# A change to a kernel

A Trainium2 kernel in raw Bass. Each change is traced through the code before it is run; then its result is given, and at the end why.

## The inputs

From the reference program:

~~~python
D_MODEL = 1024
BATCH = 1
SEQ = 256
DEPTH = 1
MIX_WIDTH = D_MODEL
HYENA_WIDTH = MIX_WIDTH // 2
HYENA_ORDER = 2
HYENA_GROUPS = 8
SHORT_CONV_WIDTH = 3
FILTER_EMB_DIM = 33
FILTER_BANDS = (FILTER_EMB_DIM - 1) // 2
FILTER_HIDDEN = 64
DECAY_TARGET = 1e-2
FAST_DECAY_PCT = 0.3
SLOW_DECAY_PCT = 1.5
ATTN_WIDTH = MIX_WIDTH - HYENA_WIDTH
ATTN_HEADS = 4
ATTN_HEAD_DIM = ATTN_WIDTH // (2 * ATTN_HEADS)
Q_BLOCK = 128
HYENA_COLS = (HYENA_ORDER + 1) * HYENA_WIDTH
IN_COLS = HYENA_COLS + 3 * ATTN_WIDTH
N_EXPERTS = 16
EC_CAPACITY_FACTOR = 2
EXPERT_FF = 2816
NORM_EPS = 1e-6
DEPTH_2 = 2
D_FF = 2816
PLE_DIM = 256
CONV_WIDTH = 3
CONV_CH = 512
S5_CH = 512
S5_GROUP = 16
S5_GROUPS = S5_CH // S5_GROUP
S5_STATE = 64
AB_IN = 3 * CONV_CH + S5_CH
N_HEADS = 8
HEAD_DIM = 128
N_KV_HEADS = 2
IDX_HEADS = 8
IDX_DIM = 64
TOPK_MAX = 256
C_SIZES = (N_HEADS * HEAD_DIM, N_KV_HEADS * HEAD_DIM, N_KV_HEADS * HEAD_DIM,
           IDX_HEADS * IDX_DIM, IDX_DIM, IDX_HEADS)
def setup_inputs(seed=0):
    out = dict(first_inputs(seed))
    for name, value in second_inputs(seed + 1).items():
        if name != "x":
            out[name + "_2"] = value
    return out
def setup_inputs(seed=0):
    import zlib
    import numpy as np
    out = dict(_drawn_inputs(seed))
    spreads = {}
    factors = {'filt_freq': 2.883,
     'hyena_norm_g': 3.883,
     'lambda_k1': 3.225,
     'lambda_k2': 2.883,
     'subln_g': 4.519,
     'ffn_norm_g': 4.702,
     'final_norm_g': 8.278,
     's5_lam_re_2': 64.0,
     's5_lam_im_2': 64.0,
     's5_log_dt_2': 64.0,
     's5_b_re_2': 64.0,
     's5_b_im_2': 64.0,
     's5_c_re_2': 64.0,
     's5_c_im_2': 64.0,
     's5_b_glu_2': 64.0,
     's5_w_glu_2': 2.764}
    for name, (base, spread) in spreads.items():
        noise = np.random.default_rng([zlib.crc32(name.encode()), seed]).standard_normal(out[name].shape)
        drawn = base * np.exp(spread * noise) if base else spread * noise
        out[name] = jnp.asarray(drawn.astype(out[name].dtype))
    for name, factor in factors.items():
        out[name] = (out[name] * factor).astype(out[name].dtype)
    return out
~~~

## The kernel

This version passes the check below. Parts that the changes do not touch are left out, as marked.

~~~python
import math
from contextlib import ExitStack
import numpy as np
import concourse.bass as bass
from concourse import mybir
F32 = mybir.dt.float32
F32R = mybir.dt.float32r
I32 = mybir.dt.int32
ALU = mybir.AluOpType
ACT = mybir.ActivationFunctionType
AX = mybir.AxisListType.X
P = 128
S = 256
ST = S // P
D = 1024
DK = D // P
EPS = 1e-6
HY = 512
HC = HY // P
NORD = 2
NF = 2 * S
FM = NF // P
EMB, HID = 33, 64
HEADS, DH = 4, 64
LAM_INIT = 0.8 - 0.6 * math.exp(0.0)
NE, CAP, FF = 16, 32, 2816
# ... lines 27 to 29 left out
FT = FG // P
# ... lines 31 to 34 left out
DOWN_SLOTS = [(0, 3), (3, 3), (6, 3), (9, 3), (12, 3), (15, 3), (18, 2), (20, 2)]
# ... lines 36 to 38 left out
CC = 512
S5G, S5C, S5N = 32, 16, 64
QH, HD, KVH, IH, ID = 8, 128, 2, 8, 64
TOPK = 64
C_IN = QH * HD + 2 * KVH * HD + IH * ID + ID + IH
SLOT = 3072
SLOTS = 8
WIDE = 12
# ... lines 47 to 52 left out
for _n, _w in [("ident", P), ("ones", P), ("ones0", P), ("group_mean", P), ("mask_b", 2), ("mask_c", 2), ("seed1", P), ("seed2", P), ("slot_no", CAP),
               ("inv_freq", 24), ("attn_g", DK), ("conv_w", 36), ("conv_b", 12), ("skip", 8), ("hy_g", HC),
               ("subln_g", 1), ("ffn_g", DK), ("filt", 3), ("conv_w2", 12), ("s5_d", 4), ("b_glu", 4), ("ln_g", 6 * DK), ("ln_b", 6 * DK), ("misc", 40)]:
    FIX[_n] = (_at, _w)
    _at += _w
FIXED = _at
LOADED = FIX["misc"][0]
X0 = 1024 if FIXED <= 1024 else FIXED
HT0 = X0 + ST * D
# ... lines 62 to 69 stand in the diff
    def __init__(self, done):
        self.done, self.count = done, 0
    def on(self, engine):
        self.engine = engine
        return self
# ... lines 75 to 81 left out
        self.last = [-1] * WIDE
# ... lines 83 to 94 left out
        self.last[s] = n
# ... lines 96 to 99 left out
class Stage:
    def __init__(self, tensor, scalar, vector, gpsimd=None):
        self.tensor, self.scalar, self.vector = tensor, scalar, vector
        self.gpsimd = gpsimd or (lambda pool: None)
# ... lines 104 to 108 left out
def setup(nc, stack):
    k = Core()
    k.nc = nc
    base = -(-nc.sbuf_base // 32) * 32
# ... lines 113 to 115 left out
    k.arena = place("arena", at_arena, [P, ARENA], F32)
    k.work = place("work", at_work, [P, WORK], F32)
# ... lines 118 to 122 left out
    k.w_high = place("w_high", at_work + 6144, [P, HIGHS, DK, P], F32R)
# ... lines 124 to 126 left out
    k.c_high = place("c_high", at_work + 4096, [P, 2, SLOT], F32R)
    k.c_hT_high = place("c_hT_high", at_work + 10240, [P, DK, S], F32R)
    k.c_hT_low = place("c_hT_low", at_arena + R0 + C_HT_LOW, [P, DK, S], F32R)
    k.ps = stack.enter_context(nc.psum_tensor("ps", [P, 8, 512], F32))
    k.norms = 0
    k.h_splits = k.w_splits = 0
    made = {}
    def sem(name):
        if name not in made:
            made[name] = stack.enter_context(nc.semaphore(name))
        return made[name]
    k.sem = sem
    k.vector_order, k.pool_order = InOrder(sem("vector_order")), InOrder(sem("pool_order"))
    k.slot_ready = [k.sem(f"slot_ready{i}") for i in range(WIDE)]
    k.ready = lambda n: k.slot_ready[Ring.slot_of(n)]
    k.slot_freed = k.sem("slot_freed")
# ... lines 143 to 146 left out
    k.ident = fix(k, "ident")
# ... lines 148 to 151 left out
def slot(k, n, width=SLOT):
    s = Ring.slot_of(n)
    if s >= SLOTS:
        return k.work[:, (s - SLOTS) * SLOT:(s - SLOTS) * SLOT + width]
    return k.ring[:, s * SLOT:s * SLOT + width]
def area(core, at, width, /, **shape):
    return view(core.arena[:, R0 + at:R0 + at + width], **shape)
def work(core, at, width, /, **shape):
    return view(core.work[:, at:at + width], **shape)
# ... lines 161 to 169 left out
        for dst, src in pairs:
# ... lines 171 to 173 left out
    c1 = 6.28125
# ... lines 175 to 178 left out
    step(vector.scalar_tensor_tensor(out=out, in0=n, scalar=-c1, in1=angle, op0=ALU.mult, op1=ALU.add))
    step(vector.scalar_tensor_tensor(out=out, in0=n, scalar=-c2, in1=out, op0=ALU.mult, op1=ALU.add))
    step(vector.scalar_tensor_tensor(out=out, in0=n, scalar=-c3, in1=out, op0=ALU.mult, op1=ALU.add))
# ... lines 182 to 185 left out
def filters(k, x, fixed, dft, filt_tables, filt_w1, filt_w2, filt_w3, zT):
# ... lines 187 to 189 left out
    turned, sin_arg, sin_done = sem("turned"), sem("sin_arg"), sem("sin_done")
# ... lines 191 to 219 left out
        for dst, src in ((z_sb[0:EMB, :], zT), (w1[0:EMB, :], filt_w1[0]), (w2[0:HID, :], filt_w2[0]),
                         (w3[0:HID, :], filt_w3[0]), (tab, filt_tables), (dft_sb, dft)):
# ... lines 222 to 269 left out
        step = k.vector_order.on(dve)
# ... lines 271 to 280 left out
        for kk in range(DK):
# ... lines 282 to 317 left out
    return load, Stage(tensor, scalar, vector)
def projections(k):
    sem = k.sem
    column_done, convolved, copied = sem("column_done"), sem("convolved"), sem("copied")
    centre_put = sem("centre_put")
    k.h_splits, k.w_splits = DK, W_IN_TILES
    win_high, win_split, hT_high, hT_split = (sem(f"ffn_{s}") for s in ("w13_high", "w13_split", "h_high", "h_split"))
    u = work(k, 0, 3072, c=12)
    qk = work(k, 3072, 2048, c=8)
    v = work(k, 5120, 1024, t=ST)
    k.u, k.qk, k.v = u, qk, v
# ... lines 329 to 333 left out
    h_parts = (k.hT_high, k.hT_low)
# ... lines 335 to 358 left out
    def scalar(act):
        def high(c):
            if c % 3 == 0:
                act.wait_ge(k.ready(c // 3), 16)
            act.activation(k.w_high[:, c % HIGHS], raw(c), ACT.Copy).then_inc(win_high, 1)
        for kk in range(DK):
# ... lines 365 to 381 left out
        step = k.vector_order.on(dve)
# ... lines 383 to 385 left out
        for kk in range(DK):
# ... lines 387 to 415 left out
    tmp = area(k, 9216, 1024, c=HC)
    inverse = area(k, 7168, 1024, c=2 * HC)
# ... lines 418 to 457 left out
    def gpsimd(pool):
        for o in range(NORD):
            for h in range(2):
                prod = prods[h]
                pool.wait_ge(product_put, 8 * o + 4 * h + 4)
                if h == 0:
                    pool.tensor_tensor(Y[:, h, :], prod[:, 0, :], prod[:, 1, :], ALU.subtract).then_inc(mixed, 1)
                pool.tensor_tensor(Y[:, 2 + h, :], prod[:, 2, :], prod[:, 3, :], ALU.add).then_inc(mixed, 1)
# ... lines 466 to 476 left out
        step = k.vector_order.on(dve)
# ... lines 478 to 507 left out
def skewed(heads, first, second, third):
    for h in range(heads + 2):
        if h < heads:
            first(h)
        if h >= 2 and third:
            third(h - 2)
        if 1 <= h <= heads and second:
            second(h - 1)
# ... lines 516 to 518 left out
    score_read, score_put = sem("score_read"), sem("score_put")
    exp_done, lam_arg, lam_exp = sem("exp_done"), sem("lam_arg"), sem("lam_exp")
    a_put, a_turned, aT_put, o_done, o_put = sem("p_put"), sem("p_turned"), sem("pT_put"), sem("o_done"), sem("o_put")
# ... lines 522 to 535 left out
    scale = DH ** -0.5
    slopes = [float(np.float32(2.0 ** (-8.0 * (i + 1) / HEADS))) for i in range(HEADS)]
    def tensor(pe):
        def scores(h):
            if h >= 2:
                pe.wait_ge(score_read, 2 * (h - 1))
            for c in range(2):
                for t in range(ST):
                    last = pe.matmul(k.ps[:, 2 * (h % 2) + c, t * S:(t + 1) * S],
                                     k.qk[c * DH:(c + 1) * DH, h, t * P:(t + 1) * P],
                                     k.qk[c * DH:(c + 1) * DH, HEADS + h, :], start=True, stop=True)
                last.then_inc(score_done, 1)
# ... lines 548 to 598 left out
        step = k.vector_order.on(dve)
# ... lines 600 to 632 left out
        def turned(h):
            dve.wait_ge(a_turned, h + 1)
            dve.tensor_copy(aT[:, h % 2], k.ps[:, 4 + h % 2, :].rearrange("p (t s) -> p t s", t=ST)).then_inc(aT_put, 1)
# ... lines 636 to 644 left out
def mixer_out(k, first, mixT, seed=None):
# ... lines 646 to 678 left out
    left = area(k, 6592, 256)
# ... lines 680 to 694 left out
        for kk in range(DK):
# ... lines 696 to 709 left out
        for kk in range(DK):
# ... lines 711 to 731 left out
        for kk in range(DK):
# ... lines 733 to 736 left out
        step = k.vector_order.on(dve)
# ... lines 738 to 750 left out
        for kk in range(DK):
# ... lines 752 to 795 left out
    turned, hidT_put, hidT_rest_put, down_done, y_put = sem("ex_turned"), sem("hidT_put"), sem("hidT_rest_put"), sem("down_done"), sem("y_put")
# ... lines 797 to 831 left out
    def gpsimd(pool):
        with pool.Fori(0, NE) as e:
            pool.wait_ge(gate_up_done, e + 1)
            pool.tensor_copy(xe, k.xin[:, :, bass.ds(e * CAP, CAP)]).then_inc(x_ready, 1)
# ... lines 836 to 887 left out
    def vector(dve):
        dve.sem_inc(y_put, 1)
        with dve.Fori(0, NE // NG) as four:
            for i in range(NG):
                for half in range(2):
                    dve.wait_ge(silu_put, four * (2 * NG) + (2 * i + half + 1))
                    last = dve.tensor_tensor(hidden[:, half * FH:(half + 1) * FH], silu[:, half * FH:(half + 1) * FH],
                                             k.ps[:, 2 + half, 0:FH], ALU.mult)
                last.then_inc(hidden_put, 1)
                dve.wait_ge(turned, four * NG + (i + 1))
                dve.tensor_copy(hidT[:, 4, :], k.ps[:, 5, 0:P])
                dve.tensor_copy(hidT[0:FR, 5, :], k.ps[0:FR, 5, P:2 * P])
                dve.tensor_copy(hidT[FR:P, 5, 0:P - CAP], k.ps[FR:P, 5, 2 * P + CAP:3 * P]).then_inc(hidT_rest_put, 1)
                dve.wait_ge(down_done, four * NG + (i + 1))
                for g in range(NG):
                    last = dve.tensor_copy(k.Y[CAP * i:CAP * (i + 1), bass.ds(four, 1), g * 256:(g + 1) * 256]
                                           .rearrange("p q d -> p (q d)"), k.ps[32 * g:32 * g + CAP, 6, 0:256])
                last.then_inc(y_put, 1)
# ... lines 906 to 908 left out
        for half in range(2):
# ... lines 910 to 933 left out
    def vector(self, dve):
        self.copy(dve, lambda out, src: dve.tensor_copy(out, src), (0, 2))
# ... lines 936 to 942 left out
    turn = Turn(k)
# ... lines 944 to 951 left out
    def vector(dve):
        step = k.vector_order.on(dve)
        for t in range(ST):
            for half in range(2):
                dve.wait_ge(sum_done, 2 * t + half + 1)
                part = k.x[:, t, half * 512:(half + 1) * 512]
                step(dve.tensor_tensor(part, part, k.ps[:, 2 * t + half, :], ALU.add))
            step(dve.tensor_tensor_reduce(sq, k.x[:, t, :], k.x[:, t, :], 1.0, 0.0, ALU.mult, ALU.add, m[:, t:t + 1]))
        dve.tensor_scalar(m[:, 2:4], m[:, 0:2], 1.0 / D, EPS, ALU.mult, ALU.add).then_inc(ms_ready, 1)
        dve.wait_ge(root, 3)
        step(dve.reciprocal(m[:, 4:6], m[:, 2:4]))
        dve.wait_ge(g_loaded, 16)
        for t in range(ST):
            dve.scalar_tensor_tensor(out=k.x[:, t, :], in0=k.x[:, t, :], scalar=m[:, 4 + t:5 + t], in1=g,
                                     op0=ALU.mult, op1=ALU.mult).then_inc(turn.x_put, 2)
        turn.vector(dve)
    return Stage(tensor, scalar, vector)
class NormAndTurn:
    def __init__(self, k, sums_done, sums_before, factor):
        sem = k.sem
        self.k, self.sums_done, self.sums_before, self.factor = k, sums_done, sums_before, factor
# ... lines 973 to 976 left out
        self.turned = sem("ln_turned")
# ... lines 978 to 991 left out
        for t, half in banks:
# ... lines 993 to 1009 left out
    def vector(self, dve):
        k = self.k
        step = k.vector_order.on(dve)
# ... lines 1013 to 1019 left out
        def scale(t):
# ... lines 1021 to 1028 left out
        for half in range(2):
# ... lines 1030 to 1034 left out
        for kk in range(DK):
            pe.matmul(k.ps[:, 2 * t + kk // 4, (kk % 4) * P:(kk % 4 + 1) * P], k.hT[:, kk, t * P:(t + 1) * P], seed,
                      start=(kk % 4 == 0), stop=False, skip_group_check=True)
FC = FF // P
# ... lines 1039 to 1044 left out
def ffn(k, u, base):
    sem = k.sem
    (h_high, h_split, w13_high, w2_high, w13_split, w2_split, pair_done, silu_put, hidden_put,
     hidden_high, hidden_split, sums_done) = (
        sem(f"ffn_{s}") for s in ("h_high", "h_split", "w13_high", "w2_high", "w13_split", "w2_split", "pair_done", "silu_put", "hidden_put", "hidden_high", "hidden_split",
                                  "sums_done"))
    norm = NormAndTurn(k, sums_done, 2 * ST * u, 0.5)
    silu = area(k, 0, 2 * S, n=2)
    hidden = area(k, 2 * S, 2 * S, n=2)
    assert R0 + 3072 <= ARENA - PARTS
    before = FC * u
    h_before, w_before = k.h_splits, k.w_splits
    k.h_splits, k.w_splits = h_before + DK, w_before + 2 * FC
    TURNS = FC // SLOTS
    def landed(c, e):
        return e * 16 + k.use.mark[base + c]
    def raw(c, w):
        return slot(k, base + c)[:, w * D:(w + 1) * D].rearrange("p (k f) -> p k f", k=DK)
    def tensor(pe):
        residual(k, pe, fix(k, "seed2"))
        def pair(c, e=0):
            b = c % 2
            for w in range(2):
                pe.wait_ge(w13_split, e * (2 * SLOTS) + (w_before + 2 * c + w + 1))
# ... lines 1069 to 1099 left out
    def scalar(act):
# ... lines 1101 to 1119 left out
        for kk in range(DK):
# ... lines 1121 to 1130 left out
        for c in range(TURNS * SLOTS, FC):
            chunk(c)
        norm.scalar(act)
    def vector(dve):
        def pair_low(c, w, e=0):
            dve.wait_ge(w13_high, e * (2 * SLOTS) + (w_before + 2 * c + w + 1))
            dve.tensor_tensor(k.w13[:, c % 2, w, 1], raw(c, w), k.w13[:, c % 2, w, 0].bitcast(F32),
                              ALU.subtract).then_inc(w13_split, 1)
        def down_low(c, e=0):
            dve.wait_ge(w2_high, e * SLOTS + (before + c + 1))
            dve.tensor_tensor(k.w2[:, c % 2, 1], slot(k, base + c)[:, 2 * D:3 * D], k.w2[:, c % 2, 0].bitcast(F32),
                              ALU.subtract).then_inc(w2_split, 1)
        def chunk(c, e=0):
            dve.wait_ge(silu_put, e * SLOTS + (before + c + 1))
# ... lines 1145 to 1155 left out
        for kk in range(DK):
# ... lines 1157 to 1172 left out
def conv_s5(k, base, s5_params):
# ... lines 1174 to 1178 left out
    B = {"column_done": 22, "copied": 8, "sin_arg": 2, "sin_done": 2}
# ... lines 1180 to 1256 left out
    norm = NormAndTurn(k, out_done, 2 * ST, 1.0)
# ... lines 1258 to 1286 left out
        step = k.vector_order.on(dve)
# ... lines 1288 to 1296 left out
        step(dve.scalar_tensor_tensor(out=sm(5), in0=sm(4), scalar=-1.0, in1=sm(4), op0=ALU.mult, op1=ALU.max))
# ... lines 1298 to 1316 left out
        t1 = wide[:, 0:256].rearrange("p (i c) -> p i c", i=16)
        t2 = wide[:, 256:512].rearrange("p (i c) -> p i c", i=16)
# ... lines 1319 to 1327 left out
        for n, src in enumerate((t3, t4)):
# ... lines 1329 to 1416 left out
    def gpsimd(pool):
        def add(j):
            part = prods[j % 3]
            pool.wait_ge(q["v_parts"], 4 * j + 4)
            pool.tensor_tensor(part[:, 0], part[:, 0], part[:, 1], ALU.add).then_inc(q["v_put"], 1)
            pool.tensor_tensor(part[:, 2], part[:, 2], part[:, 3], ALU.subtract).then_inc(q["v_put"], 1)
        add(0)
        for j in range(8):
            if j < 7:
                add(j + 1)
            c, sn = phases(j)
            part = prods[j % 3]
            for n, phase in enumerate((sn, c)):
                pool.wait_ge(q["s_put_dve"], 2 * j + n + 1)
                pool.tensor_tensor(part[:, 2 * n], part[:, 2 * n], phase, ALU.mult).then_inc(q["s_put"], 1)
    return Stage(tensor, scalar, vector, gpsimd)
def ple(k, u, base, out=None):
    sem = k.sem
    proj_done, gate_done, sig_put, part_put, turned, x_put, stored = (
        sem(f"ple_{s}") for s in ("proj_done", "gate_done", "sig_put", "part_put", "turned", "x_put", "stored"))
    before = 2 * ST * u
    h_high, h_split, w_high, w_split = (sem(f"ffn_{s}") for s in ("h_high", "h_split", "w13_high", "w13_split"))
    h_before, w_before = k.h_splits, k.w_splits
    k.h_splits, k.w_splits = h_before + DK, w_before + DK
    low = k.w_low.rearrange("p c k f -> p c (k f)")
    w_parts = lambda kk: (k.gate_high[kk // 4][:, kk % 4], low[:, 3 * Ring.slot_of(base + kk // 3) + kk % 3])
    raw = lambda kk: slot(k, base + kk // 3)[:, (kk % 3) * D:(kk % 3 + 1) * D]
    sig = area(k, 1024, 2048, n=4)
    n_proj = base + 3
    p_sb = slot(k, n_proj)[:, 2 * D:2 * D + 2 * S].rearrange("p (k s) -> p k s", k=2)
    def tensor(pe):
# ... lines 1448 to 1455 left out
        for kk in range(DK):
# ... lines 1457 to 1466 left out
        for i in range(4):
# ... lines 1468 to 1471 left out
            for j in range(4):
                kk = 4 * half + j
                src = sig[:, i, j * P:(j + 1) * P] if out is None else k.hT[:, kk, t * P:(t + 1) * P]
# ... lines 1475 to 1478 left out
        for kk in range(DK):
# ... lines 1480 to 1492 left out
    def vector(dve):
        for kk in range(DK):
            dve.wait_ge(h_high, h_before + kk + 1)
            dve.tensor_tensor(k.hsplit[:, 1, kk, :], k.hT[:, kk, :], k.hsplit[:, 0, kk, :].bitcast(F32),
                              ALU.subtract).then_inc(h_split, 1)
            dve.wait_ge(w_high, w_before + kk + 1)
            dve.tensor_tensor(w_parts(kk)[1], raw(kk), w_parts(kk)[0].bitcast(F32), ALU.subtract).then_inc(w_split, 1)
        for i in range(4):
            dve.wait_ge(sig_put, before + i + 1)
            dve.wait_ge(proj_done, before + i + 1)
            dve.tensor_tensor(sig[:, i, :], sig[:, i, :], k.ps[:, 4 + i, :], ALU.mult).then_inc(part_put, 1)
        for i in range(4):
            t, half = i // 2, i % 2
            dve.wait_ge(turned, before + i + 1)
# ... lines 1507 to 1513 left out
    return Stage(tensor, scalar, vector)
# ... lines 1515 to 1522 stand in the diff
    q.update({s: sem(s) for s in B})
    HH = QH + KVH
    WIDE, W = HH * HD, IH * ID
    ROW = WIDE + W + ID
    NPR = ST * ROW
    pr = area(k, 0, NPR, t=ST)
    qT = area(k, NPR, QH * S, h=QH)
    kT = area(k, NPR + 2048, KVH * S, h=KVH)
    qiT = area(k, NPR + 2560, 4 * S, h=4)
    kiT = area(k, NPR + 3584, S)
    v = area(k, NPR + 3840, ST * KVH * HD, t=ST)
    wi = area(k, NPR + 4352, ST * IH, t=ST)
    ki2 = area(k, NPR + 4368, ST * 2 * ID, t=ST)
    mixT = area(k, NPR + 4624, DK * S, k=DK)
# ... lines 1537 to 1609 stand in the diff
            last.then_inc(q["score_done"], 1)
        def turn(h):
            pe.wait_ge(q["p_put"], B["p_put"] + ST * (h + 1))
            if h >= 2:
                pe.wait_ge(q["pT_put"], B["pT_put"] + h - 1)
# ... lines 1615 to 1618 left out
            last.then_inc(q["p_turned"], 1)
        def outputs(h):
            pe.wait_ge(q["pT_put"], B["pT_put"] + h + 1)
            if h >= 2:
                pe.wait_ge(q["o_put"], B["o_put"] + h - 1)
            kv = h // (QH // KVH)
            for kc in range(ST):
# ... lines 1626 to 1633 stand in the diff
    def scalar(act):
        act.dma_start(causal_sb, causal).then_inc(q["loaded"], 16)
        act.dma_start(pos_i, positions).then_inc(q["loaded"], 16)
# ... lines 1637 to 1644 stand in the diff
                high(0)
        high(1)
# ... lines 1647 to 1682 stand in the diff
        skewed(QH, exponentials, None, output)
# ... lines 1684 to 1702 stand in the diff
            step(dve.tensor_scalar(ang[:, t, :], fix(k, "inv_freq"), pos[:, t:t + 1], None, ALU.mult))
# ... lines 1704 to 1731 stand in the diff
            dve.wait_ge(q["relu_put"], i + 1)
            if h:
                dve.wait_ge(q["relu_used"], i)
            dve.scalar_tensor_tensor(out=score[:, t, w], in0=relu[:, i % 4, w], scalar=wi[:, t, h:h + 1],
                                     in1=causal_sb[:, t, w] if h == 0 else score[:, t, w], op0=ALU.mult,
                                     op1=ALU.add).then_inc(q["relu_used"], 1)
        dve.wait_ge(q["relu_used"], ST * IH)
        for t in range(ST):
            w = slice(0, P * (t + 1))
            for r in range(TOPK // 8):
                src = left[:, t, w] if r else score[:, t, w]
                step(dve.max(m[:, 8:16], src))
                step(dve.match_replace(out=left[:, t, w], in_to_replace=m[:, 8:16], in_values=src, imm_value=TAKEN))
# ... lines 1745 to 1774 stand in the diff
        nonlocal loads
        loads += new
        stages.append(stage)
# ... lines 1778 to 1780 left out
    def add_ple(i, n, out=None):
        new = weights_in_slots(k, n, t["ple_w_gate_2"][i], 3, D)
# ... lines 1783 to 1787 left out
    new = weights_in_slots(k, n, t["ab_w_in_2"][0], 1, 3 * CC + S5G * S5C)
# ... lines 1789 to 1793 left out
    n = add_ffn(1, 0, n)
# ... lines 1795 to 1802 stand in the diff
    add_ple(1, n, out)
    return loads, stages
def laid_out_second(a):
# ... lines 1806 to 1815 left out
    w2 = np.asarray(a["ffn_w2_2"]).reshape(4, FC, P, D)
# ... lines 1817 to 1827 stand in the diff
                                   .reshape(2, P, 2 * S)),
        "ple_proj": np.ascontiguousarray(np.asarray(a["ple_w_proj_2"]).reshape(2, PLE // P, P, D).transpose(0, 2, 1, 3)
# ... lines 1830 to 1833 left out
def weights_in_slots(k, first, w, rows_per_slot, cols, r0=0):
    chunks = w.shape[0] // P
    out = []
    for i in range(-(-chunks // rows_per_slot)):
        c0, c1 = i * rows_per_slot, min((i + 1) * rows_per_slot, chunks)
# ... lines 1839 to 1843 left out
def program(nc, t, out):
    with ExitStack() as stack:
# ... lines 1846 to 1853 left out
        first_loads, first = filters(k, t["x"], t["fixed"], t["dft"], t["filt_tables"], t["filt_w1"], t["filt_w2"],
# ... lines 1855 to 1862 left out
        with nc.Block() as block:
            @block.sync
            def _(sync):
# ... lines 1866 to 1949 left out
    tiles = [down[:, g, m * P:(m + 1) * P] if m < FT else np.concatenate([down[:, g, FT * P:], down[:, g + 1, FT * P:]], 1)
             for g, m in DOWN_TILES]
# ... lines 1952 to 1969 left out
~~~

## The check

Each version is built for the chip and then run in the instruction-level simulator with its race detector on. The run must end, and the outputs must be finite and agree with the reference within bounds. A version can fail by a data race, a semaphore race, a deadlock, NaN or inf, wrong values, a read of memory that it has not written, or a refusal by the build. The simulator fills memory that was never written with NaN and refuses most reads of bytes that still belong to an earlier tile.

## Change 1, to the kernel above

~~~diff
--- before.py
+++ after.py
@@ -62,8 +62,9 @@
 R0 = HT0 + DK * S
 PARTS = 4096 + 1024
 W_IN_TILES = 24
-C_TILE = 384
-C_SLOTS = 6
+C_WIDTH = [320, 264, 384, 384, 384, 384]
+C_SLOTS = len(C_WIDTH)
+C_FIRST = [sum(C_WIDTH[:_n]) for _n in range(C_SLOTS)]
 C_HT_LOW = 8336
 HIGHS = 6
 class InOrder:
@@ -1515,8 +1516,7 @@
 def sparse_attention(k, base, causal, positions):
     sem = k.sem
     n_out = base + C_SLOTS
-    names = ("loaded", "rope_done", "turned",
-             "turned_act", "turned_dve", "index_done", "relu_put", "relu_used")
+    names = ("loaded", "vector_put", "turned", "turned_put", "index_done", "relu_put", "relu_used", "pool_put")
     q = {s: sem(f"dsa_{s}") for s in names}
     B = {"column_done": 38, "copied": 24, "sin_arg": 3, "sin_done": 4, "score_done": 2 * HEADS, "score_read": 2 * HEADS, "score_put": HEADS, "exp_done": 4 * HEADS, "p_put": ST * HEADS,
          "p_turned": HEADS, "pT_put": HEADS, "o_done": HEADS, "o_put": HEADS}
@@ -1537,73 +1537,112 @@
     assert R0 + NPR + 4624 + DK * S <= ARENA and NPR + 4624 == C_HT_LOW
     out_done, out_tensor = mixer_out(k, n_out, mixT, fix(k, "seed1"))
     norm = NormAndTurn(k, out_done, 4 * ST, 1.0)
-    score = area(k, 0, 512, t=ST)
-    left = area(k, 512, 512, t=ST)
-    relu = area(k, 1024, 1024, n=4)
-    keep = area(k, 2048, 512, t=ST)
     s = k.arena[:, X0:X0 + 4 * ST * S].rearrange("p (b t s) -> p b t s", b=4, t=ST)
-    pT = area(k, 1024, 1024, b=2, c=ST)
+    score = k.arena[:, X0:X0 + 512].rearrange("p (t s) -> p t s", t=ST)
+    left = k.arena[:, X0 + 512:X0 + 1024].rearrange("p (t s) -> p t s", t=ST)
+    relu = k.arena[:, X0 + 1024:X0 + 2048].rearrange("p (n s) -> p n s", n=4)
+    pT = area(k, 0, 1024, b=2, c=ST)
     causal_sb = work(k, 0, 512, t=ST)
     pos_i = work(k, 512, ST).bitcast(I32)
     pos = work(k, 514, ST)
     ang, arg, rev = work(k, 520, 48, t=ST), work(k, 568, 96, n=2, t=ST), work(k, 664, 48, t=ST)
     trig = work(k, 712, 96, n=2, t=ST)
-    tmp = [work(k, 1024 + 320 * i, 320) for i in range(4)]
+    tmp = [work(k, 1024 + 144 * i, 144) for i in range(4)]
+    tmp_pool = [work(k, 1600 + 96 * i, 96) for i in range(4)]
+    keep = work(k, 2048, 512, t=ST)
     m = misc(k, 0, 40)
+    neg = lambda h: m[:, 16 + 2 * (h % 4):18 + 2 * (h % 4)]
+    total = lambda h: m[:, 24 + 2 * (h % 4):26 + 2 * (h % 4)]
     scale = HD ** -0.5
     NOT = -1e30
     TAKEN = -2e30
     h_high, h_split, w_high, w_split = (sem(f"ffn_{s}") for s in ("h_high", "h_split", "w13_high", "w13_split"))
     h_before, w_before = k.h_splits, k.w_splits
     k.h_splits, k.w_splits = h_before + DK, w_before + 2 * C_SLOTS
-    WIDTH = [C_TILE] * (C_SLOTS - 1) + [S]
-    FIRST = [C_TILE * n for n in range(C_SLOTS - 1)] + [C_IN - S]
     low = k.w_low.rearrange("p c k f -> p (c k f)")
+    POOL_LOWS = {(4, 0): 2, (4, 1): 3, (5, 0): 5}
+    INDEX_TURNS = 3
     def by_chunk(v, n):
-        return v[:, 0:DK * WIDTH[n]].rearrange("p (k f) -> p k f", k=DK)
+        return v[:, 0:DK * C_WIDTH[n]].rearrange("p (k f) -> p k f", k=DK)
     def w_part(n, part):
         at = Ring.slot_of(base + n) * SLOT
         return by_chunk(low[:, at:at + SLOT] if part else k.c_high[:, n % 2], n)
+    def rows(half):
+        return slice(4 * half, 4 * half + 4)
+    def split_low(engine, n, half):
+        engine.wait_ge(w_high, w_before + 2 * n + half + 1)
+        return engine.tensor_tensor(w_part(n, 1)[:, rows(half)], by_chunk(slot(k, base + n), n)[:, rows(half)],
+                                    w_part(n, 0)[:, rows(half)].bitcast(F32), ALU.subtract)
+    def rope(engine, step, buffers, c0, heads, width, a0, half):
+        part = pr[:, :, c0:c0 + heads * width].rearrange("p t (h d) -> p t h d", d=width)
+        t1, t2 = part[:, :, :, 0:half], part[:, :, :, half:2 * half]
+        sin, cos = (trig[:, n, :, a0:a0 + half].unsqueeze(2).to_broadcast([P, ST, heads, half]) for n in range(2))
+        p = [x[:, 0:ST * heads * half].rearrange("p (t h d) -> p t h d", t=ST, d=half) for x in buffers]
+        step(engine.tensor_tensor(p[0], t1, cos, ALU.mult))
+        step(engine.tensor_tensor(p[1], t2, sin, ALU.mult))
+        step(engine.tensor_tensor(p[2], t2, cos, ALU.mult))
+        step(engine.tensor_tensor(p[3], t1, sin, ALU.mult))
+        step(engine.tensor_tensor(t1, p[0], p[1], ALU.subtract))
+        return engine.tensor_tensor(t2, p[2], p[3], ALU.add)
     h_parts = (k.c_hT_high, k.c_hT_low)
-    BLOCKS = ([(qT[:, h, :], h * HD) for h in range(QH)] + [(kT[:, h, :], (QH + h) * HD) for h in range(KVH)]
-              + [(qiT[:, h, :], WIDE + h * P) for h in range(4)] + [(kiT, None)])
+    INDEX = [(qiT[:, h, :], WIDE + h * P) for h in range(4)] + [(kiT, None)]
+    PAIRS = [((kT[:, 0, :], QH * HD), (kT[:, 1, :], (QH + 1) * HD))] + [
+        ((qT[:, h, :], h * HD), (qT[:, h + 1, :], (h + 1) * HD)) for h in range(0, QH, 2)]
+    PAIR_BANK = (4, 5, 6, 7, 6)
     def tensor(pe):
-        for n in range(C_SLOTS):
-            if n >= 4:
-                pe.wait_ge(q["copied"], B["copied"] + 2 * (n - 3))
+        def columns(n, between=lambda kk: None):
+            if n >= 2:
+                pe.wait_ge(q["copied"], B["copied"] + 2 * (n - 1))
             for kk in range(DK):
                 if n == 0:
                     pe.wait_ge(h_split, h_before + kk + 1)
                 if kk % 4 == 0:
-                    pe.wait_ge(w_split, w_before + 2 * n + kk // 4 + 1)
+                    if (n, kk // 4) in POOL_LOWS:
+                        pe.wait_ge(q["pool_put"], POOL_LOWS[n, kk // 4])
+                    else:
+                        pe.wait_ge(w_split, w_before + 2 * n + kk // 4 + 1 - sum(x < (n, kk // 4) for x in POOL_LOWS))
                 for t in range(ST):
                     for at, (i, j) in enumerate(((0, 0), (0, 1), (1, 0))):
-                        last = pe.matmul(k.ps[:, (2 * n + t) % 8, 0:WIDTH[n]], h_parts[i][:, kk, t * P:(t + 1) * P],
+                        last = pe.matmul(k.ps[:, 2 * (n % 2) + t, 0:C_WIDTH[n]], h_parts[i][:, kk, t * P:(t + 1) * P],
                                          w_part(n, j)[:, kk, :], start=(kk == 0 and at == 0), stop=(kk == DK - 1 and at == 2))
                     if kk == DK - 1:
                         last.then_inc(q["column_done"], 1)
-        pe.drain().then_inc(k.slot_freed, C_SLOTS)
-        pe.wait_ge(q["rope_done"], 1)
-        pe.wait_ge(q["copied"], B["copied"] + ST * C_SLOTS)
-        for i, (_, at) in enumerate(BLOCKS):
-            for t in range(ST):
-                src = ki2[:, t, :] if at is None else pr[:, t, at:at + P]
-                last = pe.transpose(k.ps[:, i // 2, (i % 2) * S + t * P:(i % 2) * S + (t + 1) * P], src, k.ident)
-            if i % 2 or i == len(BLOCKS) - 1:
-                last.then_inc(q["turned"], 1)
-        pe.wait_ge(q["turned_act"], 4)
-        pe.wait_ge(q["turned_dve"], 4)
-        for i in range(ST * IH):
+                between(kk)
+        def turn_index(kk):
+            if kk != 5:
+                return
+            pe.wait_ge(q["vector_put"], 1)
+            for i, (_, at) in enumerate(INDEX):
+                for t in range(ST):
+                    src = ki2[:, t, :] if at is None else pr[:, t, at:at + P]
+                    last = pe.transpose(k.ps[:, 4 + i // 2, (i % 2) * S + t * P:(i % 2) * S + (t + 1) * P], src, k.ident)
+                if i % 2 or i == len(INDEX) - 1:
+                    last.then_inc(q["turned"], 1)
+        def index(i):
             t, h = i // IH, i % IH
-            if i >= 8:
-                pe.wait_ge(q["relu_put"], i - 7)
+            if i == 0:
+                pe.wait_ge(q["turned_put"], INDEX_TURNS)
+            if i >= 4:
+                pe.wait_ge(q["relu_put"], i - 3)
             r = ID * (h % 2)
-            pe.matmul(k.ps[:, i % 8, 0:P * (t + 1)], qiT[r:r + ID, h // 2, t * P:(t + 1) * P], kiT[r:r + ID, 0:P * (t + 1)],
+            pe.matmul(k.ps[:, 4 + i % 4, 0:P * (t + 1)], qiT[r:r + ID, h // 2, t * P:(t + 1) * P], kiT[r:r + ID, 0:P * (t + 1)],
                       start=True, stop=True).then_inc(q["index_done"], 1)
-        pe.wait_ge(q["relu_put"], ST * IH)
+        def index_early(kk):
+            if kk >= 3:
+                index(2 * (kk - 3))
+                index(2 * (kk - 3) + 1)
+        def index_late(kk):
+            if kk < 3:
+                index(10 + 2 * kk)
+                index(11 + 2 * kk)
+        def turn_pair(i):
+            for j, (_, at) in enumerate(PAIRS[i]):
+                for t in range(ST):
+                    last = pe.transpose(k.ps[:, PAIR_BANK[i], j * S + t * P:j * S + (t + 1) * P], pr[:, t, at:at + P], k.ident)
+            last.then_inc(q["turned"], 1)
         def scores(h):
             if h >= 2:
-                pe.wait_ge(q["score_read"], B["score_read"] + h - 1)
+                pe.wait_ge(q["score_read"], B["score_read"] + 2 * (h - 1))
             for t in range(ST):
                 last = pe.matmul(k.ps[:, h % 2, t * S:(t + 1) * S], qT[:, h, t * P:(t + 1) * P],
                                  kT[:, h // (QH // KVH), :], start=True, stop=True)
@@ -1626,8 +1665,29 @@
                 last = pe.matmul(k.ps[:, 4 + h % 2, 0:S], v[:, kc, kv * HD:(kv + 1) * HD], pT[:, h % 2, kc, :],
                                  start=(kc == 0), stop=(kc == ST - 1))
             last.then_inc(q["o_done"], 1)
+        columns(0)
+        columns(1)
+        columns(2, turn_index)
+        columns(3, index_early)
+        columns(4, index_late)
+        pe.wait_ge(q["relu_put"], ST * IH)
+        pe.wait_ge(q["pool_put"], 4)
+        turn_pair(0)
+        turn_pair(1)
+        columns(5)
+        pe.drain().then_inc(k.slot_freed, C_SLOTS)
+        pe.wait_ge(q["pool_put"], 6)
+        turn_pair(2)
+        pe.wait_ge(q["copied"], B["copied"] + ST * C_SLOTS)
+        pe.wait_ge(q["turned_put"], INDEX_TURNS + 2)
         scores(0)
-        skewed(QH, lambda h: scores(h + 1) if h + 1 < QH else None, turn, outputs)
+        scores(1)
+        pe.wait_ge(q["vector_put"], 2)
+        turn_pair(3)
+        pe.wait_ge(q["turned_put"], INDEX_TURNS + 3)
+        turn_pair(4)
+        pe.wait_ge(q["turned_put"], INDEX_TURNS + 5)
+        skewed(QH, lambda h: scores(h + 1) if 1 <= h < QH - 1 else None, turn, outputs)
         pe.wait_ge(q["o_put"], B["o_put"] + QH)
         out_tensor(pe)
         norm.tensor(pe)
@@ -1637,8 +1697,32 @@
         def high(n):
             act.wait_ge(k.ready(base + n), k.use.mark[base + n])
             for half in range(2):
-                rows = slice(4 * half, 4 * half + 4)
-                act.activation(w_part(n, 0)[:, rows], by_chunk(slot(k, base + n), n)[:, rows], ACT.Copy).then_inc(w_high, 1)
+                act.activation(w_part(n, 0)[:, rows(half)], by_chunk(slot(k, base + n), n)[:, rows(half)],
+                               ACT.Copy).then_inc(w_high, 1)
+        PLACES = ((0, W + ID, pr, WIDE, 1.0), (W + ID, W + ID + IH, wi, 0, IH ** -0.5 * ID ** -0.5),
+                  (584, 840, pr, QH * HD, 1.0), (840, 1096, v, 0, 1.0), (1096, C_IN, pr, 0, 1.0))
+        def copies(n):
+            for t in range(ST):
+                act.wait_ge(q["column_done"], B["column_done"] + 2 * n + t + 1)
+                for c0, c1, to, at, factor in PLACES:
+                    a0, a1 = max(c0, C_FIRST[n]), min(c1, C_FIRST[n] + C_WIDTH[n])
+                    if a0 < a1:
+                        last = act.activation(to[:, t, at + a0 - c0:at + a1 - c0],
+                                              k.ps[:, 2 * (n % 2) + t, a0 - C_FIRST[n]:a1 - C_FIRST[n]], ACT.Copy, scale=factor)
+                last.then_inc(q["copied"], 1)
+        def relus(first, last):
+            for i in range(first, last):
+                t = i // IH
+                act.wait_ge(q["index_done"], i + 1)
+                if i >= 4:
+                    act.wait_ge(q["relu_used"], i - 3)
+                act.activation(relu[:, i % 4, 0:P * (t + 1)], k.ps[:, 4 + i % 4, 0:P * (t + 1)],
+                               ACT.Relu).then_inc(q["relu_put"], 1)
+        def pair_put(i):
+            act.wait_ge(q["turned"], INDEX_TURNS + i + 1)
+            for j, (to, _) in enumerate(PAIRS[i]):
+                last = act.activation(to, k.ps[:, PAIR_BANK[i], j * S:(j + 1) * S], ACT.Copy)
+            last.then_inc(q["turned_put"], 1)
         for kk in range(DK):
             act.activation(k.c_hT_high[:, kk, :], k.hT[:, kk, :], ACT.Copy).then_inc(h_high, 1)
             if kk == 0:
@@ -1647,36 +1731,32 @@
         for n in range(2):
             act.wait_ge(q["sin_arg"], B["sin_arg"] + n + 1)
             act.activation(trig[:, n], arg[:, n], ACT.Sin).then_inc(q["sin_done"], 1)
-        PLACES = ((0, 1280, pr, 0, 1.0), (1280, 1536, v, 0, 1.0), (1536, 1536 + W + ID, pr, WIDE, 1.0),
-                  (1536 + W + ID, C_IN, wi, 0, IH ** -0.5 * ID ** -0.5))
-        for i in range(ST * C_SLOTS):
-            n, t = i // 2, i % 2
-            act.wait_ge(q["column_done"], B["column_done"] + i + 1)
-            for c0, c1, to, at, factor in PLACES:
-                a0, a1 = max(c0, C_TILE * n), min(c1, C_TILE * (n + 1))
-                if a0 < a1:
-                    last = act.activation(to[:, t, at + a0 - c0:at + a1 - c0], k.ps[:, i % 8, a0 - FIRST[n]:a1 - FIRST[n]],
-                                          ACT.Copy, scale=factor)
-            last.then_inc(q["copied"], 1)
-            if t == 1 and n + 2 < C_SLOTS:
-                high(n + 2)
-        for b in (1, 3, 5, 7):
+        copies(0)
+        high(2)
+        copies(1)
+        high(3)
+        for b in range(INDEX_TURNS):
             act.wait_ge(q["turned"], b + 1)
-            for j in range(2):
-                if 2 * b + j < len(BLOCKS):
-                    last = act.activation(BLOCKS[2 * b + j][0], k.ps[:, b, j * S:(j + 1) * S], ACT.Copy)
-            last.then_inc(q["turned_act"], 1)
-        for i in range(ST * IH):
-            t = i // IH
-            act.wait_ge(q["index_done"], i + 1)
-            if i >= 4:
-                act.wait_ge(q["relu_used"], i - 3)
-            act.activation(relu[:, i % 4, 0:P * (t + 1)], k.ps[:, i % 8, 0:P * (t + 1)], ACT.Relu).then_inc(q["relu_put"], 1)
+            for i in range(2 * b, min(2 * b + 2, len(INDEX))):
+                last = act.activation(INDEX[i][0], k.ps[:, 4 + b, (i % 2) * S:(i % 2 + 1) * S], ACT.Copy)
+            last.then_inc(q["turned_put"], 1)
+        copies(2)
+        high(4)
+        relus(0, 10)
+        copies(3)
+        relus(10, 16)
+        high(5)
+        copies(4)
+        pair_put(0)
+        pair_put(1)
+        copies(5)
+        for i in range(2, 5):
+            pair_put(i)
         def exponentials(h):
             act.wait_ge(q["score_put"], B["score_put"] + h + 1)
             for t in range(ST):
-                act.activation(s[:, h % 4, t, :], s[:, h % 4, t, :], ACT.Exp, bias=m[:, 2 * (h % 2) + t:2 * (h % 2) + t + 1],
-                               accum_out=m[:, 4 + 2 * (h % 2) + t:5 + 2 * (h % 2) + t]).then_inc(q["exp_done"], 1)
+                act.activation(s[:, h % 4, t, :], s[:, h % 4, t, :], ACT.Exp, scale=-1.0, bias=neg(h)[:, t:t + 1],
+                               accum_out=total(h)[:, t:t + 1]).then_inc(q["exp_done"], 1)
         def output(h):
             act.wait_ge(q["o_done"], B["o_done"] + h + 1)
             act.activation(mixT[:, h, :], k.ps[:, 4 + h % 2, 0:S], ACT.Copy).then_inc(q["o_put"], 1)
@@ -1684,19 +1764,17 @@
         norm.scalar(act)
     def vector(dve):
         step = k.vector_order.on(dve)
-        def lows(n):
-            for half in range(2):
-                rows = slice(4 * half, 4 * half + 4)
-                dve.wait_ge(w_high, w_before + 2 * n + half + 1)
-                dve.tensor_tensor(w_part(n, 1)[:, rows], by_chunk(slot(k, base + n), n)[:, rows],
-                                  w_part(n, 0)[:, rows].bitcast(F32), ALU.subtract).then_inc(w_split, 1)
+        def lows(n, half):
+            split_low(dve, n, half).then_inc(w_split, 1)
         for kk in range(DK):
             dve.wait_ge(h_high, h_before + kk + 1)
             dve.tensor_tensor(k.c_hT_low[:, kk, :], k.hT[:, kk, :], k.c_hT_high[:, kk, :].bitcast(F32),
                               ALU.subtract).then_inc(h_split, 1)
             if kk == 0:
-                lows(0)
-        lows(1)
+                lows(0, 0)
+                lows(0, 1)
+        lows(1, 0)
+        lows(1, 1)
         dve.wait_ge(q["loaded"], 32)
         step(dve.tensor_copy(pos, pos_i))
         for t in range(ST):
@@ -1704,28 +1782,15 @@
         step(range_reduce(step, dve, arg[:, 0], ang, rev))
         step(dve.scalar_tensor_tensor(out=arg[:, 1], in0=arg[:, 0], scalar=-1.0, in1=arg[:, 0], op0=ALU.mult, op1=ALU.max))
         dve.tensor_scalar(arg[:, 1], arg[:, 1], -1.0, math.pi / 2, ALU.mult, ALU.add).then_inc(q["sin_arg"], 2)
+        lows(2, 0)
+        lows(2, 1)
         dve.wait_ge(q["sin_done"], B["sin_done"] + 2)
-        for n in range(2, C_SLOTS):
-            lows(n)
-        dve.wait_ge(q["copied"], B["copied"] + ST * C_SLOTS)
-        for c0, heads, width, a0, half in ((0, HH, HD, 0, 16), (WIDE, IH + 1, ID, 16, 8)):
-            part = pr[:, :, c0:c0 + heads * width].rearrange("p t (h d) -> p t h d", d=width)
-            t1, t2 = part[:, :, :, 0:half], part[:, :, :, half:2 * half]
-            sin, cos = (trig[:, n, :, a0:a0 + half].unsqueeze(2).to_broadcast([P, ST, heads, half]) for n in range(2))
-            p = [x[:, 0:ST * heads * half].rearrange("p (t h d) -> p t h d", t=ST, d=half) for x in tmp]
-            step(dve.tensor_tensor(p[0], t1, cos, ALU.mult))
-            step(dve.tensor_tensor(p[1], t2, sin, ALU.mult))
-            step(dve.tensor_tensor(p[2], t2, cos, ALU.mult))
-            step(dve.tensor_tensor(p[3], t1, sin, ALU.mult))
-            step(dve.tensor_tensor(t1, p[0], p[1], ALU.subtract))
-            step(dve.tensor_tensor(t2, p[2], p[3], ALU.add))
+        dve.wait_ge(q["copied"], B["copied"] + 4)
+        step(rope(dve, step, tmp, WIDE, IH + 1, ID, 16, 8))
         step(dve.tensor_copy(ki2[:, :, 0:ID], pr[:, :, WIDE + W:ROW]))
-        dve.tensor_copy(ki2[:, :, ID:2 * ID], pr[:, :, WIDE + W:ROW]).then_inc(q["rope_done"], 1)
-        for b in (0, 2, 4, 6):
-            dve.wait_ge(q["turned"], b + 1)
-            for j in range(2):
-                last = dve.tensor_copy(BLOCKS[2 * b + j][0], k.ps[:, b, j * S:(j + 1) * S])
-            last.then_inc(q["turned_dve"], 1)
+        dve.tensor_copy(ki2[:, :, ID:2 * ID], pr[:, :, WIDE + W:ROW]).then_inc(q["vector_put"], 1)
+        lows(3, 0)
+        lows(3, 1)
         for i in range(ST * IH):
             t, h = i // IH, i % IH
             w = slice(0, P * (t + 1))
@@ -1745,30 +1810,50 @@
             step(dve.tensor_scalar(left[:, t, w], left[:, t, w], TAKEN, -NOT, ALU.is_equal, ALU.mult))
             step(dve.scalar_tensor_tensor(out=keep[:, t, w], in0=left[:, t, w], scalar=NOT, in1=causal_sb[:, t, w],
                                           op0=ALU.add, op1=ALU.add))
+            if t == 0:
+                lows(5, 1)
         step(dve.tensor_copy(keep[:, 0, P:S], causal_sb[:, 0, P:S]))
+        dve.wait_ge(q["copied"], B["copied"] + ST * C_SLOTS)
+        rope(dve, step, tmp, 5 * HD, 3, HD, 0, 16).then_inc(q["vector_put"], 1)
         def weights(h):
-            b = h % 2
-            neg = m[:, 2 * b:2 * b + 2]
             dve.wait_ge(q["score_done"], B["score_done"] + h + 1)
-            dve.scalar_tensor_tensor(out=s[:, h % 4], in0=k.ps[:, b, :].rearrange("p (t s) -> p t s", t=ST), scalar=scale,
-                                     in1=keep, op0=ALU.mult, op1=ALU.add).then_inc(q["score_read"], 1)
-            dve.wait_ge(q["score_read"], B["score_read"] + h + 1)
-            step(dve.tensor_reduce(neg, s[:, h % 4], AX, ALU.max))
-            dve.tensor_scalar(neg, neg, -1.0, None, ALU.mult).then_inc(q["score_put"], 1)
-        def normalise(h):
-            b = h % 2
-            total = m[:, 4 + 2 * b:6 + 2 * b]
+            if h >= 4:
+                dve.wait_ge(q["p_turned"], B["p_turned"] + h - 3)
+            for t in range(ST):
+                dve.tensor_tensor_reduce(s[:, h % 4, t, :], k.ps[:, h % 2, t * S:(t + 1) * S], keep[:, t, :], -scale, 3e38,
+                                         ALU.add, ALU.min, neg(h)[:, t:t + 1]).then_inc(q["score_read"], 1)
+            dve.wait_ge(q["score_read"], B["score_read"] + 2 * h + 2)
+            dve.sem_inc(q["score_put"], 1)
+        def inverse(h):
             dve.wait_ge(q["exp_done"], B["exp_done"] + 2 * h + 2)
-            step(dve.reciprocal(total, total))
+            dve.reciprocal(total(h), total(h)).then_inc(q["vector_put"], 1)
+        def turned(h):
+            dve.wait_ge(q["p_turned"], B["p_turned"] + h + 1)
+            if h >= 2:
+                dve.wait_ge(q["o_done"], B["o_done"] + h - 1)
+            dve.tensor_copy(pT[:, h % 2], k.ps[:, 2 + h % 2, :].rearrange("p (c s) -> p c s", c=ST)).then_inc(q["pT_put"], 1)
+        skewed(QH, weights, inverse, turned)
+        norm.vector(dve)
+    def gpsimd(pool):
+        step = k.pool_order.on(pool)
+        pool.wait_ge(q["sin_done"], B["sin_done"] + 2)
+        pool.wait_ge(q["copied"], B["copied"] + 6)
+        rope(pool, step, tmp_pool, QH * HD, KVH, HD, 0, 16).then_inc(q["pool_put"], 1)
+        for half in range(2):
+            split_low(pool, 4, half).then_inc(q["pool_put"], 1)
+        pool.wait_ge(q["copied"], B["copied"] + 8)
+        pool.wait_ge(q["pool_put"], 1)
+        rope(pool, step, tmp_pool, 0, 2, HD, 0, 16).then_inc(q["pool_put"], 1)
+        split_low(pool, 5, 0).then_inc(q["pool_put"], 1)
+        pool.wait_ge(q["copied"], B["copied"] + 10)
+        pool.wait_ge(q["pool_put"], 4)
+        rope(pool, step, tmp_pool, 2 * HD, 3, HD, 0, 16).then_inc(q["pool_put"], 1)
+        for h in range(QH):
+            pool.wait_ge(q["vector_put"], 2 + h + 1)
             for t in range(ST):
-                dve.tensor_scalar(s[:, h % 4, t, :], s[:, h % 4, t, :], total[:, t:t + 1], None, ALU.mult).then_inc(q["p_put"], 1)
-        def turned(h):
-            b = h % 2
-            dve.wait_ge(q["p_turned"], B["p_turned"] + h + 1)
-            dve.tensor_copy(pT[:, b], k.ps[:, 2 + b, :].rearrange("p (c s) -> p c s", c=ST)).then_inc(q["pT_put"], 1)
-        skewed(QH, weights, normalise, turned)
-        norm.vector(dve)
-    return Stage(tensor, scalar, vector)
+                pool.tensor_scalar(s[:, h % 4, t, :], s[:, h % 4, t, :], total(h)[:, t:t + 1], None,
+                                   ALU.mult).then_inc(q["p_put"], 1)
+    return Stage(tensor, scalar, vector, gpsimd)
 def second(k, t, base, out):
     loads, stages = [], []
     def add(new, stage):
@@ -1795,8 +1880,7 @@
     new = []
     for i in range(C_SLOTS):
         k.use.landing(n + i)
-        new.append((n + i, [(slot(k, n + i), t["c_w_tiles"][i]) if i < C_SLOTS - 1
-                            else (slot(k, n + i, DK * S), t["c_w_rest"])]))
+        new.append((n + i, [(slot(k, n + i, DK * C_WIDTH[i]), t[f"c_w_{i}"])]))
     new += weights_in_slots(k, n + C_SLOTS, t["c_w_out_2"][0], 3, D)
     add(new, sparse_attention(k, n, t["causal"], t["positions"]))
     n = add_ffn(1, 1, n + C_SLOTS + 3)
@@ -1817,11 +1901,11 @@
     t, s = np.arange(S)[:, None], np.arange(S)[None, :]
     causal = np.where(s <= t, 0.0, -1e30).astype(np.float32)
     c_w = np.asarray(a["c_w_in_2"][0]).reshape(DK, P, C_IN)
-    tiles = C_SLOTS - 1
+    wq, wk, wv, wx = np.split(c_w, [QH * HD, (QH + KVH) * HD, (QH + 2 * KVH) * HD], 2)
+    c_w = np.concatenate([wx, wk, wv, wq], 2)
     return {
-        "c_w_tiles": np.ascontiguousarray(c_w[:, :, 0:tiles * C_TILE].reshape(DK, P, tiles, C_TILE).transpose(2, 1, 0, 3)
-                                          .reshape(tiles, P, SLOT)),
-        "c_w_rest": np.ascontiguousarray(c_w[:, :, C_IN - S:].transpose(1, 0, 2).reshape(P, DK * S)),
+        **{f"c_w_{i}": np.ascontiguousarray(c_w[:, :, at:at + w].transpose(1, 0, 2).reshape(P, DK * w))
+           for i, (at, w) in enumerate(zip(C_FIRST, C_WIDTH))},
         "ffn_w": np.concatenate([w1, w3, w2], 3),
         "s5_params": np.ascontiguousarray(np.concatenate(params, 1)),
         "pT": np.ascontiguousarray(np.asarray(a["p_2"])[:, 0].transpose(0, 2, 1).reshape(2, PLE // P, P, S).transpose(0, 2, 1, 3)
~~~

### Trace

1. Hunks in order.
 - Constants: `C_WIDTH`, `C_FIRST` replace `C_TILE`; six slots, widths 320, 264, 384 four times.
 - Names: `vector_put`, `turned_put`, `pool_put` replace the rope and turned semaphores.
 - Areas: `score`, `left`, `relu` move to X0, `pT` to area 0, `keep` to work 2048; `tmp` shrinks, `tmp_pool` is new; `neg` and `total` get four buffers.
 - Helpers: `POOL_LOWS`, `split_low`, `rope`.
 - Tensor: columns on banks 0-3, index turns on 4-6, index products on 4-7, pair turns on 4-7.
 - Scalar: new `PLACES`, interleaved copies, relus and pair puts; Exp with scale -1.
 - Vector: fewer lows, two ropes, a fused reduce.
 - Gpsimd: three ropes, three lows, the weight multiply.
 - Loads and layout: `c_w_{i}` with columns ordered wx, wk, wv, wq.

2. Widths. C_IN = 1024 + 512 + 512 + 64 + 8 = 2120. C_FIRST is 0, 320, 584, 968, 1352, 1736, and 1736 + 384 = 2120. The host order gives wx 0-584, wk 584-840, wv 840-1096, wq from 1096. `PLACES` uses the same edges. Slot bytes: DK * 384 = 3072 = SLOT. The layout agrees.

3. Does each rope read finished columns? The pool waits copied +6, so columns below 968 are put, K included. At +8, columns below 1352 give 256 of Q, heads 0-1. At +10, columns below 1736 give 640, heads 0-4, and the rope covers 2-4. The vector rope covers 5-7 after +12, and its index rope after +4 covers 0-576. All five reads are covered by those waits.

4. PSUM banks. `columns(n)` writes 2*(n%2)+t and waits copied 2*(n-1) for n >= 2: for n=2 that is 2, the copies of n=0; for n=5 it is 8, those of n=3. Index product i=0 waits `turned_put` 3, so banks 4-6 are read; i=4 waits `relu_put` 1 and i=15 waits 12. `turn_pair(0)` follows `relu_put` 16. `turn_pair(4)` reuses bank 6 after `turned_put` 6, which counts pair 2. `scores(0)` on bank 0 follows copied +12. Every bank reuse has its wait.

5. `pool_put` values: rope K gives 1, (4,0) 2, (4,1) 3, rope Q0-1 gives 4, (5,0) 5, rope Q2-4 gives 6. The dictionary has 2, 3, 5, and the tensor engine waits 4 before pairs 0 and 1 and 6 before pair 2. `tmp_pool` reuse waits on 1 and on 4. These match. `vector_put`: ki2 1, the rope of heads 5-7 gives 2, then 3+h per inverse; the pool waits 2+h+1. It matches.

6. Overlaid memory. Could `s` at X0 overwrite `score`, `left` or `relu` too early? Vector writes `s` after its own stepped selection and after `relu_used` reached 16. `s` for h >= 4 waits `p_turned` h-3, which also follows the pool multiply of head h-4, so `neg` and `total` are free. `pT` overlays `pr`; its first write follows `p_turned`, and the tensor engine issues and completes matmuls in order, so all pair turns have read `pr`. `c_high[:, 0]` is overwritten by high(2) after copies(0), whose `column_done` follows both lows. These accesses are ordered.

7. Arithmetic. The final norm's `tensor_tensor_reduce(..., 1.0, 0.0, ALU.mult, ALU.add, ...)` shows scale, then initial value. Here s = -scale*(score + keep), with the minimum taken as -max. Exp(-s + neg) = exp(scale*score - max). Masked entries are about -8.8e28 and give 0. `keep` is 0 where kept, so the values are right. Operands: one PSUM input on vector; none of the printed pool operands is in PSUM.

8. Progress inside the stage. Scalar runs copies(0), high(2), copies(1), high(3), the index turns, copies(2), high(4), relus 0-9. Index products 0-9 are issued in columns(3) at kk 3-7, then 10-15 in columns(4) at kk 0-2. Copies(3) comes before relus(10,16), and product 15 needs `relu_put` 12, which scalar reaches without columns(4) finishing. high(5) follows, so `lows(5, 1)` on vector, after `relu_used` 16, finds its w_high. No cycle inside the stage.

9. `w_split` inside the stage. Vector increments at (0,0), (0,1), (1,0), (1,1), (2,0), (2,1), (3,0), (3,1), (5,1): nine. For (5,1) the tensor engine waits w_before + 10 + 1 + 1 - 3 = w_before + 9. For (3,1) it waits +8. Inside the stage the waits are met.

10. What does the next user expect? `k.h_splits, k.w_splits = h_before + DK, w_before + 2 * C_SLOTS` still reserves 12. For w_high this is right: scalar makes 6 * 2 = 12. For `w_split`, the semaphore `ffn_w13_split`, vector made 9 and the pool's three lows increment `pool_put`. The removed `lows` loop made all twelve. Does a line make up the three? The only `sem_inc` in the new vector code is on `score_put`. `mixer_out` and the norm are partly left out, but unchanged, and the passing version balanced with twelve from this stage. So the semaphore stands three below `k.w_splits`.

11. Followed to `ffn(1, 1)`. There w_before = k.w_splits = W, while `ffn_w13_split` holds W - 3. The tensor engine's pair waits `e * (2 * SLOTS) + (w_before + 2 * c + w + 1)`. For c=0, w=0 it wants W+1, which needs four lows: (0,0), (0,1), (1,0), (1,1). Whether vector gets that far depends on left-out loop lines. Even if it does, FC = 22 chunks give 44 increments, so the value ends at W + 41. The tensor engine for c=21 waits for W+43 and W+44. The increments of `ple` on the same semaphore come on vector after this ffn, whose `chunk(c)` waits on `silu_put`, and that needs the finished pair. The wait is never met.

12. Could the shortfall cause an earlier race instead? The semaphore is too low, so waits pass later, never too early, and only vector increments it. No race arises from it.

13. Weighing. Sparse attention itself traces clean. The certain fault on every schedule is the missing three increments of `ffn_w13_split` against the reserved twelve, met in the feed-forward stage after the attention, with the tensor engine stuck on that wait and the other engines behind it. The forecast is a deadlock.

Verdict before the run: it deadlocks (chance of passing: 4 in 100).

### Result

The version deadlocked.

~~~text
DeadlockException: Deadlock detected!
simulate(): machine quiescent with 42 timeline(s) still parked — deadlock:
  core 0 I-11168: parked on SemWait { wait: SyncWait { sync_type: semaphore, id: 209, ant_name: Some("ffn_silu_put"), wait_mode: sem_ge_reg, wait_value: None, wait_reg: Some("DVE_tmp_11165") }, receive_overhead_ns: 7 }
  core 0 I-11662: parked on SemWait { wait: SyncWait { sync_type: semaphore, id: 115, ant_name: Some("tensor_passed"), wait_mode: sem_ge_imm, wait_value: Some(14), wait_reg: None }, receive_overhead_ns: 8 }
  core 0 I-504: parked on SemWait { wait: SyncWait { sync_type: semaphore, id: 114, ant_name: Some("slot_freed"), wait_mode: sem_ge_imm, wait_value: Some(487), wait_reg: None }, receive_overhead_ns: 0 }
  core 0 I-6220: parked on SemWait { wait: SyncWait { sync_type: semaphore, id: 145, ant_name: Some("ffn_w13_split"), wait_mode: sem_ge_imm, wait_value: Some(178), wait_reg: None }, receive_overhead_ns: 29 }
[cut]
~~~

## Trying a fix

Step 10 found it. The printed part of the cut message has I-6220 waiting for `ffn_w13_split` at 178, likely `w_before + 2` for chunk 0 with `w_before` 176, and I-11168 waiting for `ffn_silu_put` behind it. Vector must supply the three, ordered after this stage's `w_split` waits.

~~~diff
--- before.py
+++ after.py
@@ -1815,4 +1815,5 @@
         step(dve.tensor_copy(keep[:, 0, P:S], causal_sb[:, 0, P:S]))
         dve.wait_ge(q["copied"], B["copied"] + ST * C_SLOTS)
+        dve.sem_inc(w_split, len(POOL_LOWS))
         rope(dve, step, tmp, 5 * HD, 3, HD, 0, 16).then_inc(q["vector_put"], 1)
         def weights(h):
~~~

Nine increments plus three give the reserved twelve. The added line follows the vector wait for `copied` at +12, which follows `columns(5)` and so all of this stage's waits on `w_split`; no wait there can count it early. The next stage's increments come later on vector. What remains is a fault hidden by the deadlock, in the attention's values or a later count. The trace found none, so a pass is likely. Chance of passing: 85 in 100.

The patched version passed the check.

The run confirms that nine increments plus three restore the reserved twelve; it does not single out the reading of 178, which rests on left-out stages, and the patched version was not run on a chip. "Vector must supply the three, ordered after this stage's `w_split` waits" is too strong: order after the counted increments also serves, and the reservation could be lowered, with a separate base for `w_high`. The patch cures the fault and gives up no part of the change.

## Why change 1 failed

The rule comes from the code: `k.w_splits` must equal the increments made on `ffn_w13_split`, because the later stages take it as `w_before`. Before the change, `lows` made all twelve on vector, one for each half of six slots, so the reservation and the count agreed. A chip would hang too: no printed instruction of the failing version supplies the missing increments.

The trace in hindsight. The forecast before the first run was right. Step 10 decided it. One label is false: step 2 says "Slot bytes", but 3072 counts 4-byte elements per partition. The sizes still agree, so its conclusion holds. In step 7, "Masked entries are about -8.8e28" fits only part of them: an entry that is both unselected and masked by `causal_sb` has -2e30 in `keep`, which scales to about -1.8e29. Its exponential is 0 all the same.

Step 11 left the place of the stall open and fell back on "for c=21 waits for W+43 and W+44". If all 44 lows ran, the value would be W + 41 and the first unmet wait W + 42, at c=20, w=1. The parked value fits W + 2, at c=0, w=1, if W is 176: 24 from the projections, three feed-forwards at 44, one `ple` at 8 and this stage's 12. That order of stages is partly left out, so an early stall is likely, not shown.

Step 11 rested on left-out loop lines, step 10 on partly hidden stages, and step 7 on the argument order read from another call. The patched version passed with the attention's arithmetic and its pool work unchanged, which bears out the conclusion of step 7 on values.

To carry over. When part of an engine's work moves to another engine and signals another semaphore, recount the increments left on the old one against any running base that later stages inherit, and check separately each other semaphore that shares that base.
